# A change to a kernel

A Trainium2 kernel in Tile. Each change is traced through the code before it is run; then its result is given, and at the end why.

## The inputs

From the reference program:

~~~python
D_MODEL = 1024
BATCH = 1
SEQ = 512
DEPTH = 1
D_MIX = D_MODEL
D_RNN = D_MIX // 2
RNN_BLOCKS = 8
RNN_BW = D_RNN // RNN_BLOCKS
CONV_W = 4
RG_C = 8.0
D_ATT = D_MIX - D_RNN
HEAD_DIM = 64
N_HEADS = D_ATT // HEAD_DIM
Q_BLOCK = 128
D_FF = 2816
N_IN = 2 * D_RNN + 3 * D_ATT
EPS = 1e-6
kernel_name = "hybrid_rglru_stickbreaking_macaron"
_drawn_inputs = setup_inputs
def setup_inputs(seed: int = 0) -> dict:
    key = jax.random.key(seed)
    ks = jax.random.split(key, 24)
    f32 = jnp.float32
    def nrm(k, shape, scale):
        return jax.random.normal(k, shape, f32) * scale
    def gain(k, n):
        return 1.0 + 0.02 * jax.random.normal(k, (DEPTH, n), f32)
    a_base = jax.random.uniform(ks[13], (DEPTH, D_RNN), f32, 0.9, 0.999)
    s = a_base ** (1.0 / RG_C)
    rg_lambda = jnp.log(s) - jnp.log1p(-s)
    return {
        "x": nrm(ks[0], (BATCH, SEQ, D_MODEL), 1.0),
        "ffn1_norm": gain(ks[1], D_MODEL),
        "ffn1_w_gate": nrm(ks[2], (DEPTH, D_MODEL, D_FF), D_MODEL ** -0.5),
        "ffn1_w_up": nrm(ks[3], (DEPTH, D_MODEL, D_FF), D_MODEL ** -0.5),
        "ffn1_w_down": nrm(ks[4], (DEPTH, D_FF, D_MODEL), D_FF ** -0.5),
        "mix_norm": gain(ks[5], D_MODEL),
        "w_in": nrm(ks[6], (DEPTH, D_MODEL, N_IN), D_MODEL ** -0.5),
        "conv_w": nrm(ks[7], (DEPTH, CONV_W, D_RNN), CONV_W ** -0.5),
        "conv_b": nrm(ks[8], (DEPTH, D_RNN), 0.01),
        "rg_w_a": nrm(ks[9], (DEPTH, RNN_BLOCKS, RNN_BW, RNN_BW), RNN_BW ** -0.5),
        "rg_b_a": nrm(ks[10], (DEPTH, D_RNN), 0.01),
        "rg_w_x": nrm(ks[11], (DEPTH, RNN_BLOCKS, RNN_BW, RNN_BW), RNN_BW ** -0.5),
        "rg_b_x": nrm(ks[12], (DEPTH, D_RNN), 0.01),
        "rg_lambda": rg_lambda,
        "q_norm": gain(ks[14], HEAD_DIM),
        "k_norm": gain(ks[15], HEAD_DIM),
        "rnn_out_norm": gain(ks[16], D_RNN),
        "attn_out_norm": gain(ks[17], D_ATT),
        "w_out": nrm(ks[18], (DEPTH, D_MIX, D_MODEL), D_MIX ** -0.5),
        "ffn2_norm": gain(ks[19], D_MODEL),
        "ffn2_w_gate": nrm(ks[20], (DEPTH, D_MODEL, D_FF), D_MODEL ** -0.5),
        "ffn2_w_up": nrm(ks[21], (DEPTH, D_MODEL, D_FF), D_MODEL ** -0.5),
        "ffn2_w_down": nrm(ks[22], (DEPTH, D_FF, D_MODEL), D_FF ** -0.5),
    }
def setup_inputs(seed=0):
    import zlib
    import numpy as np
    out = dict(_drawn_inputs(seed))
    spreads = {}
    factors = {'ffn1_norm': 5.355,
     'mix_norm': 2.892,
     'rg_b_a': 64.0,
     'rg_b_x': 64.0,
     'q_norm': 8.0,
     'k_norm': 8.0,
     'rnn_out_norm': 133.124,
     'attn_out_norm': 137.052,
     'ffn2_norm': 30.559,
     'conv_b': 6.765}
    for name, (base, spread) in spreads.items():
        noise = np.random.default_rng([zlib.crc32(name.encode()), seed]).standard_normal(out[name].shape)
        drawn = base * np.exp(spread * noise) if base else spread * noise
        out[name] = __import__('jax').numpy.asarray(drawn.astype(out[name].dtype))
    for name, factor in factors.items():
        out[name] = (out[name] * factor).astype(out[name].dtype)
    return out
~~~

## The kernel

This version passes the check below. Parts that the changes do not touch are left out, as marked.

~~~python
from contextlib import ExitStack, nullcontext
import concourse.bass as bass
import concourse.tile as tile
from concourse import mybir
from concourse.masks import make_identity
from concourse._compat import with_exitstack
F32 = mybir.dt.float32
F32R = mybir.dt.float32r
BF16 = mybir.dt.bfloat16
AF = mybir.ActivationFunctionType
ALU = mybir.AluOpType
PSUM = bass.MemoryType.PSUM
P = 128
T = 512
D = 1024
KD = D // P
DFF = 2816
NF = DFF // P
DR = 512
NJ = DR // P
NB = T // P
HD = 64
NH = 8
EPS = 1e-6
RG_C = 8.0
PLAIN = 6
CHUNKS = [6, 6, 6, 4]
TH = T // 2
WARM = 9
WEIGH = (1, 4, 5, 7, 9, 10, 13, 15, 16, 19)
FILL = (4, 8, 12, 16)
REST = (18, 23, 23)
C_G1, C_GM, C_G2 = 0, 8, 16
C_CW, C_CB, C_BA, C_BX, C_LAM = 24, 40, 44, 48, 52
C_RN, C_AN, C_QN, C_KN = 56, 60, 64, 65
NVEC = 66
@with_exitstack
def hybrid_layer_kernel(
# ... lines 39 to 54 left out
):
    nc = tc.nc
    const = ctx.enter_context(tc.tile_pool(name="const", bufs=1))
    wpool = ctx.enter_context(tc.tile_pool(name="wpool", bufs=3))
    xpool = ctx.enter_context(tc.tile_pool(name="xpool", bufs=1))
    stat = ctx.enter_context(tc.tile_pool(name="stat", bufs=2))
    banks = {}
    def psum(name, **tags):
        if banks:
            banks.pop("stack").close()
        banks["stack"] = ExitStack()
        banks["pool"] = banks["stack"].enter_context(
            tc.tile_pool(name=f"ps_{name}", bufs=1, space=PSUM, reuse_waits="tile")
        )
        banks["tags"] = tags
    def f32(ap):
        return ap.bitcast(F32)
    def bank(name, tag="b"):
        return banks["pool"].tile([P, T], F32, tag=tag, name=name, bufs=banks["tags"][tag])
    mhalf = const.tile([P, 8], F32, tag="mhalf", name="mhalf")
    nc.vector.memset(mhalf, -0.5)
    warm = const.tile([P, 8], F32, tag="warm", name="warm")
    nc.scalar.activation(warm, mhalf, AF.Sigmoid)
    vec = const.tile([P, NVEC], F32, tag="vec", name="vec")
    nc.sync.dma_start(vec, vecs)
    zero = const.tile([P, 1], F32, tag="zero", name="zero")
    nc.vector.memset(zero, 0.0)
    ones = const.tile([P, P], F32, tag="ones", name="ones")
    nc.vector.memset(ones, 1.0)
    ident = const.tile([P, P], F32, tag="ident", name="ident")
    make_identity(nc, ident)
    fut = const.tile([P, P], F32, tag="fut", name="fut")
    nc.vector.memset(fut, 0.0)
    nc.gpsimd.affine_select(
        out=fut, in_=fut, pattern=[[-1, P]], compare_op=ALU.is_gt, fill=-1e30, base=0, channel_multiplier=1
    )
    ident_b = const.tile([P, P], BF16, tag="ident_b", name="ident_b")
    nc.vector.tensor_copy(ident_b, ident)
    fut_b = const.tile([P, P], BF16, tag="fut_b", name="fut_b")
    nc.vector.tensor_copy(fut_b, fut)
    x = [xpool.tile([P, T], F32, tag=f"x{k}", name=f"x{k}") for k in range(KD)]
    def weights(src, name, n=KD * P, rows=1):
        raw = wpool.tile([P, n], F32, tag="wr", name=f"r_{name}")
        nc.sync.dma_start(raw if rows == 1 else raw.rearrange("p (k m) -> p k m", k=rows), src)
        return parts(raw, name, n)
    def parts(raw, name, n):
        hi = wpool.tile([P, n], F32R, tag="wh", name=f"h_{name}", bufs=4)
        nc.scalar.copy(hi, raw)
        lo = wpool.tile([P, n], F32R, tag="wl", name=f"l_{name}", bufs=4)
        nc.vector.tensor_sub(lo, raw, f32(hi))
        return hi, lo
    def weights_early(*args):
        with tc.high_priority(offset=200):
            return weights(*args)
    def mm3(out_, wh, wl, ah, al, start, stop):
        nc.tensor.matmul(out_, wh, ah, start=start, stop=False)
        nc.tensor.matmul(out_, wh, al, start=False, stop=False)
        nc.tensor.matmul(out_, wl, ah, start=False, stop=stop)
    class Normed:
        def __init__(self, name):
            self.name = name
            self.h, self.l = {}, {}
            self.acc = None
        def add(self, xk, gain, j):
            n = self.name
            h = xpool.tile([P, T], F32R, tag="xh", name=f"xh_{n}{j}", bufs=8)
            high = nc.scalar.activation(h, xk, AF.Copy, scale=gain)
            l = xpool.tile([P, T], F32R, tag="xl", name=f"xl_{n}{j}", bufs=8)
            nc.vector.scalar_tensor_tensor(
                l, xk, gain, f32(h), op0=ALU.mult, op1=ALU.subtract
            )
            self.h[j], self.l[j] = h, l
            return high
        def square(self, xk, j, engine=None):
            n = self.name
            if self.acc is None:
                self.acc = stat.tile([P, T], F32, tag="sqa", name=f"sqa_{n}", bufs=1)
                nc.scalar.activation(self.acc, xk, AF.Square)
            else:
                sq = stat.tile([P, T], F32, tag="sq", name=f"sq_{n}{j}")
                nc.scalar.activation(sq, xk, AF.Square)
                (engine or nc.gpsimd).tensor_add(self.acc, self.acc, sq)
        def rsqrt(self, dim, tag="y"):
            n = self.name
            pt = self.pt = bank(f"pst_{n}", tag)
            for b in range(NB):
                self.summed = nc.tensor.matmul(
                    pt[:, b : b + 1],
                    self.acc[:, b * P : (b + 1) * P],
                    ones[:, 0:1],
                    start=True,
                    stop=True,
                )
            m = stat.tile([P, NB], F32, tag="m", name=f"m_{n}")
            nc.vector.tensor_scalar(
                m, pt[:, 0:NB], 1.0 / dim, EPS, op0=ALU.mult, op1=ALU.add
            )
            r = stat.tile([P, NB], F32, tag="r", name=f"r_{n}")
            nc.gpsimd.tensor_tensor(r, m, mhalf[:, 0:NB], op=ALU.pow)
            self.r = r
        def spread(self, same=False):
            n, r = self.name, self.r
            pt = self.pt if same else bank(f"psr_{n}", "y")
            for b in range(NB):
                self.spreading = nc.tensor.transpose(
                    pt[:, b * P : (b + 1) * P], r[:, b : b + 1].to_broadcast([P, P]), ident
                )
            rb = stat.tile([P, T], F32, tag="rb", name=f"rb_{n}", bufs=1)
            nc.scalar.copy(rb, pt)
            self.rb = rb
    B11, B21, B22, T1, T2, T3, T4 = range(7)
    def ffn(name, xn, wg, wu, wd, first, done):
        def products(f, between=None, tag="b"):
            n = f"{name}{f}"
            c = f % 2 * KD * P
            gh, gl = weights(wg[f // 2][:, c : c + KD * P], f"g{n}")
            uh, ul = weights(wu[f // 2][:, c : c + KD * P], f"u{n}")
            pg, pu = (bank(f"{p}{n}", tag) for p in ("pg", "pu"))
            each = ((pg, gh, gl), (pu, uh, ul))
            order = [(e, k) for e in each for k in range(KD)]
            if f == 0:
                order = [(e, k) for k in range(KD) for e in each]
            for i, ((pt, wh, wl), k) in enumerate(order):
                s = slice(k * P, (k + 1) * P)
                mm3(pt, wh[:, s], wl[:, s], xn.h[k], xn.l[k], k == 0, k == KD - 1)
                if between and i == KD - 1:
                    between()
            return pg, pu
        if first:
            ahead = first()
            ahead.append(products(len(ahead), tag="y"))
        else:
            ahead = [products(0), products(1)]
            xn.rsqrt(D)
            ahead.append(products(len(ahead), xn.spread, "y"))
        rb = xn.rb
        with tc.tile_pool(name=f"ffn_{name}", bufs=1, reuse_waits="tile") as fp:
            def flat(ap):
                return ap.rearrange("p c t -> p (c t)")
            def pair_tiles(p):
                n = f"{name}{p}"
                g = fp.tile([P, 4, TH], F32, tag="g", name=f"gg{n}", bufs=2)
                u = fp.tile([P, 4, TH], F32, tag="u", name=f"uu{n}")
                return g, u
            def split(u, p, i):
                n = f"{name}{p}"
                h = fp.tile([P, 2, T], F32R, tag=f"hh{i}", name=f"hh{n}")
                l = fp.tile([P, 2, T], F32R, tag=f"hl{i}", name=f"hl{n}")
                for t in range(2):
                    src = flat(u[:, 2 * t : 2 * t + 2, :])
                    nc.scalar.copy(h[:, t, :], src)
                    nc.vector.tensor_sub(l[:, t, :], src, f32(h[:, t, :]))
                return [(h[:, t, :], l[:, t, :]) for t in range(2)]
            def plain(p, i):
                g, u = pair_tiles(p)
                for t in range(2):
                    f = 2 * p + t
                    if f == len(ahead):
                        ahead.append(products(f))
                    gg, uu = flat(g[:, 2 * t : 2 * t + 2, :]), flat(u[:, 2 * t : 2 * t + 2, :])
                    pg, pu = ahead[f]
                    nc.vector.tensor_mul(gg, pg, rb)
                    nc.scalar.activation(gg, gg, AF.Silu)
                    nc.vector.tensor_mul(uu, pu, rb)
                    last = nc.vector.tensor_mul(uu, uu, gg)
                    if f < PLAIN - 2:
                        plain.last = last
                return split(u, p, i)
            held = {}
            def operands():
                extra = [6]
                def tiles(n):
                    if extra[0]:
                        extra[0] -= 1
                        i = extra[0]
                        return [fp.tile([P, 2, TH], F32R, tag=f"x{c}{i}", name=f"x{c}_{n}") for c in "hl"]
                    return [
                        xpool.tile([P, 2, TH], F32R, tag=f"x{c}", name=f"x{c}_{n}", bufs=8) for c in "hl"
                    ]
                for k in range(KD // 2):
                    n = f"s{name}{k}"
                    b = fp.tile([P, 8, TH], F32, tag="b", name=f"b{n}")
# ... lines 237 to 240 left out
                    nc.vector.tensor_sub(
                        b[:, 4:8:2, :], b[:, 1:4:2, :], b[:, 0:1, :].to_broadcast([P, 2, TH])
                    )
                    for o, t, m in ((5, 4, 3), (7, 5, 2)):
# ... lines 245 to 261 left out
            def matrix(w, c, p):
                n = f"{c}{name}{p}"
                q = 4 * P
                raw = fp.tile([P, 4, q], F32, tag="raw", name=f"r{n}", bufs=3)
                nc.sync.dma_start(raw, w[p].rearrange("p (s w) -> p s w", s=4))
                sums = fp.tile([P, 3, q], F32, tag="sums", name=f"s{n}", bufs=2)
# ... lines 268 to 280 left out
                def get(group):
# ... lines 282 to 284 left out
                    hi = wpool.tile([P, width], F32R, tag="wh", name=f"h_{n}{group}", bufs=4)
                    lo = wpool.tile([P, width], F32R, tag="wl", name=f"l_{n}{group}", bufs=4)
# ... lines 287 to 295 left out
                px, py = (bank(f"p{i}{n}", "b")[:, :TH] for i in "xy")
                def product(pt, group, half, b, start):
                    wh, wl = get(group)
                    for k in range(KD // 2):
                        s = slice((half * 4 + k) * P, (half * 4 + k + 1) * P)
                        bh, bl = held[k, b]
                        for i, (l, r) in enumerate(((wh, bh), (wh, bl), (wl, bh))):
                            nc.tensor.matmul(
                                pt, l[:, s], r, start=start and k == 0 and i == 0,
                                stop=k == KD // 2 - 1 and i == 2, skip_group_check=True,
                            )
# ... lines 307 to 312 left out
            def fast(p, i):
                g, u = pair_tiles(p)
                def keep(o, c):
                    def after(pt):
                        nc.scalar.copy(o[:, c, :], pt)
                    return after
                def add(o, c):
                    def after(pt):
                        nc.vector.tensor_add(o[:, c, :], pt, o[:, c, :])
                    return after
                def last_gate(pt):
                    nc.scalar.activation(g[:, 2, :], pt, AF.Silu, scale=-1.0)
                both = {}
# ... lines 326 to 373 left out
    pt = bank("warm")
    for _ in range(WARM):
        nc.tensor.matmul(pt[:, :P], ones, ones, start=True, stop=True)
    n1 = Normed("a")
    def first_products():
        with tc.tile_pool(name="first", bufs=1, reuse_waits="tile") as fi:
# ... lines 380 to 382 left out
            for i in range(len(ws)):
                raw.append(fi.tile([P, KD * P], F32, tag=f"wr{i}", name=f"first_r{i}"))
                hi.append(fi.tile([P, KD * P], F32R, tag=f"wh{i}", name=f"first_h{i}"))
                lo.append(fi.tile([P, KD * P], F32R, tag=f"wl{i}", name=f"first_l{i}"))
# ... lines 387 to 425 left out
    nm = Normed("m")
    def into(norm, c, squares=True):
        def done(k):
            done.last = norm.add(x[k], vec[:, c + k : c + k + 1], k)
            if squares:
                norm.square(x[k], k)
        return done
# ... lines 433 to 435 left out
    mp = mix.enter_context(tc.tile_pool(name="mix", bufs=2, reuse_waits="tile"))
    lam = vec[:, C_LAM : C_LAM + NJ]
    sm = [mp.tile([P, NJ], F32, tag=f"lam{i}", name=f"lam{i}", bufs=1) for i in range(5)]
# ... lines 439 to 451 left out
    half_c = mp.tile([P, NJ], F32, tag="half_c", name="half_c", bufs=1)
    nc.vector.tensor_scalar_mul(half_c, sm[4], RG_C / 2)
    neg_c = mp.tile([P, NJ], F32, tag="neg_c", name="neg_c", bufs=1)
    nc.vector.tensor_scalar_mul(neg_c, sm[4], -RG_C)
    gq = mp.tile([P, 1], F32, tag="gq", name="gq", bufs=1)
    nc.vector.tensor_scalar_mul(gq, vec[:, C_QN : C_QN + 1], HD**-0.5)
    gk = vec[:, C_KN : C_KN + 1]
    def blockdiag(src, name):
        raw = wpool.tile([P, NJ * P], F32, tag="wr", name=f"bd{name}")
        nc.sync.dma_start(raw, src)
        hi = rp.tile([P, NJ * P], F32R, tag=f"bdh{name}", name=f"bdh{name}", bufs=1)
        nc.scalar.copy(hi, raw)
        lo = rp.tile([P, NJ * P], F32R, tag=f"bdl{name}", name=f"bdl{name}", bufs=1)
        nc.vector.tensor_sub(lo, raw, f32(hi))
        return hi, lo
    def v1(c):
        return vec[:, c : c + 1]
    rnn = ExitStack()
    rp = rnn.enter_context(tc.tile_pool(name="rnn", bufs=1, reuse_waits="tile"))
    tau = rp.tile([P, NJ, T], F32, tag="tau", name="tau")
    dec = rp.tile([P, NJ, T], F32, tag="dec", name="dec")
    ix, gel, conv = [], [], []
    def project(j, between=None):
        ws = [weights_early(w_rg[c], f"{n}{j}") for c, n in ((j, "xr"), (NJ + j, "ga"))]
        pts = [bank(f"p{n}{j}", "y" if (j, n) == (0, "ga") else "b") for n in ("xr", "ga")]
# ... lines 477 to 486 left out
    def convolve(j, pr, pg):
        xr = rp.tile([P, T + 3], F32, tag="xr", name=f"xr{j}")
        nc.vector.memset(xr[:, 0:3], 0.0)
        nc.vector.tensor_mul(xr[:, 3:], pr, nm.rb)
        g = rp.tile([P, T], F32, tag=f"gel{j}", name=f"gel{j}")
        nc.vector.tensor_mul(g, pg, nm.rb)
        xc = rp.tile([P, T], F32, tag="xc", name=f"xc{j}", bufs=2)
# ... lines 494 to 500 left out
        xch = rp.tile([P, T], F32R, tag="xch", name=f"xch{j}", bufs=2)
        nc.scalar.copy(xch, xc)
        xcl = rp.tile([P, T], F32R, tag="xcl", name=f"xcl{j}", bufs=2)
        nc.vector.tensor_sub(xcl, xc, f32(xch))
        conv.append((xc, xch, xcl))
        g2 = rp.tile([P, T], F32, tag="g2", name=f"g2{j}")
# ... lines 507 to 510 left out
        nc.scalar.activation(g2, g2, AF.Sigmoid)
        nc.gpsimd.tensor_mul(g, g, g2)
        gel.append(g)
    def gate(j):
        xc, xch, xcl = conv[j]
        s = slice(j * P, (j + 1) * P)
        pa = bank(f"pa{j}", "y")
        mm3(pa, bah[:, s], bal[:, s], xch, xcl, True, True)
        px = bank(f"px{j}", "y")
        mm3(px, bxh[:, s], bxl[:, s], xch, xcl, True, True)
        nc.scalar.activation(dec[:, j, :], pa, AF.Sigmoid, bias=v1(C_BA + j))
        nc.scalar.activation(tau[:, j, :], dec[:, j, :], AF.Tanh, scale=half_c[:, j : j + 1])
        i = rp.tile([P, T], F32, tag=f"ix{j}", name=f"ix{j}")
        box["gate"] = nc.scalar.activation(i, px, AF.Sigmoid, bias=v1(C_BX + j))
        nc.gpsimd.tensor_mul(i, i, xc)
        ix.append(i)
    yrh, yrl = [], []
    box = {}
    yn = Normed("r")
    def recur():
        with tc.issue_after(box["gate"].ins):
            for j in range(NJ):
                last = nc.scalar.activation(dec[:, j, :], dec[:, j, :], AF.Exp, scale=neg_c[:, j : j + 1])
        with tc.issue_after(last.ins):
            last = nc.scalar.activation(tau, tau, AF.Sqrt)
        with tc.issue_after(last.ins):
            nc.scalar.activation(warm, mhalf, AF.Sigmoid)
        for j in range(NJ):
            nc.vector.tensor_mul(ix[j], ix[j], tau[:, j, :])
            nc.vector.scalar_tensor_tensor(
                ix[j], dec[:, j, :], 1.0, ix[j], op0=ALU.add, op1=ALU.mult
            )
            nc.vector.tensor_tensor_scan(
                tau[:, j, :], dec[:, j, :], ix[j], 0.0, op0=ALU.mult, op1=ALU.add
            )
            nc.vector.tensor_mul(gel[j], gel[j], tau[:, j, :])
            yn.square(gel[j], j, nc.vector)
    def rnn_out():
        yn.spread(same=True)
        for j in range(NJ):
            nc.vector.tensor_mul(gel[j], gel[j], yn.rb)
            h = xpool.tile([P, T], F32R, tag="xh", name=f"yrh{j}", bufs=8)
            nc.scalar.activation(h, gel[j], AF.Copy, scale=v1(C_RN + j))
            l = xpool.tile([P, T], F32R, tag="xl", name=f"yrl{j}", bufs=8)
            nc.vector.scalar_tensor_tensor(
                l, gel[j], v1(C_RN + j), f32(h), op0=ALU.mult, op1=ALU.subtract
            )
            yrh.append(h)
            yrl.append(l)
    qkT = {}
    for n in "qk":
        for p in "hl":
            qkT[n + p] = mp.tile([P, NJ, T], F32R, tag=f"{n}T{p}", name=f"{n}T{p}", bufs=1)
    v = []
    def project_qkv(c, n, between):
        pts = [bank(f"p{n}{b}", "y" if n == "v" and b > 1 else "b") for b in range(NB)]
        done = 0
        for kk in range(KD // 2):
            wh, wl = weights_early(w_qkv[c, kk], f"{n}{kk}")
            ks = (2 * kk, 2 * kk + 1)
            order = [(k, b) for k in ks for b in range(NB)]
            if kk == KD // 2 - 1 or n == "v" and kk == 0:
                order = [(k, b) for b in range(NB) for k in ks]
            for k, b in order:
                t = slice(b * P, (b + 1) * P)
                s = slice((k % 2) * DR, (k % 2 + 1) * DR)
                mm3(pts[b], nm.h[k][:, t], nm.l[k][:, t], wh[:, s], wl[:, s], k == 0, k == KD - 1)
                done += 1
                if done in between:
                    between[done]()
        return pts
    def heads(ap):
        return ap.rearrange("p (h d) -> p h d", h=NH)
    def norm_heads(n, pts):
        nats = []
        for b in range(NB):
            rb = nm.r[:, b : b + 1]
            sq = rp.tile([P, DR], F32, tag="nsq", name=f"nsq{n}{b}", bufs=1)
            nc.scalar.activation(sq, pts[b], AF.Square, scale=rb)
            m = stat.tile([P, NH], F32, tag="m8", name=f"m8{n}{b}")
            nc.vector.tensor_reduce(m, heads(sq), axis=mybir.AxisListType.X, op=ALU.add)
            nc.vector.tensor_scalar(m, m, 1.0 / HD, EPS, op0=ALU.mult, op1=ALU.add)
            r = stat.tile([P, NH], F32, tag="r8", name=f"r8{n}{b}")
            nc.gpsimd.tensor_tensor(r, m, mhalf, op=ALU.pow)
            tag, bufs = ("nat", 3) if n == "q" else (("xch", "xcl")[b % 2], 2)
            nat = rp.tile([P, DR], F32, tag=tag, name=f"nat{n}{b}", bufs=bufs)
            nc.vector.scalar_tensor_tensor(
                heads(nat),
                heads(pts[b]),
                rb,
                r.unsqueeze(2).to_broadcast([P, NH, HD]),
                op0=ALU.mult,
                op1=ALU.mult,
            )
            nats.append(nat)
        return nats
    def turn(n, nats):
        for b, nat in enumerate(nats):
            pt = bank(f"pt{n}{b}")
            for j in range(NJ):
                s = slice(j * P, (j + 1) * P)
                nc.tensor.transpose(pt[:, s], nat[:, s], ident)
            gain = gq if n == "q" else gk
            dh = qkT[n + "h"][:, :, b * P : (b + 1) * P]
            dl = qkT[n + "l"][:, :, b * P : (b + 1) * P]
            src = pt.rearrange("p (j t) -> p j t", j=NJ)
            nc.scalar.activation(dh, src, AF.Copy, scale=gain)
            nc.vector.scalar_tensor_tensor(
                dl, src, gain, f32(dh), op0=ALU.mult, op1=ALU.subtract
            )
    pj = [project(0)]
    nm.rsqrt(D)
    pj.append(project(1, nm.spread))
    bah, bal = blockdiag(bd_a, "a")
    bxh, bxl = blockdiag(bd_x, "x")
    convolve(0, *pj[0])
    convolve(1, *pj[1])
    pq = project_qkv(0, "q", {16: lambda: gate(0), 28: lambda: gate(1)})
    nq = norm_heads("q", pq)
    pj.append(project(2))
    convolve(2, *pj[2])
    turn("q", nq)
    pj.append(project(3, lambda: gate(2)))
    convolve(3, *pj[3])
    def gate_and_recur():
        gate(3)
        recur()
    pk = project_qkv(1, "k", {8: gate_and_recur})
    nk = norm_heads("k", pk)
    pv = project_qkv(
        2, "v", {9: lambda: yn.rsqrt(DR, "b"), 13: rnn_out, 27: lambda: turn("k", nk)}
    )
    for b in range(NB):
        rb = nm.r[:, b : b + 1]
        v.append(mp.tile([P, DR], F32, tag=f"v{b}", name=f"v{b}", bufs=1))
        nc.scalar.activation(v[b], pv[b], AF.Copy, scale=rb)
    rnn.close()
    psum("att", z=4, w=3, y=1)
    def project_out(k, c, yh, yl, tag, ws, after=None):
        wh, wl = ws
        pt = bank(f"po{c}_{k}", tag)
        with tc.issue_after(after.ins) if after else nullcontext():
            for j in range(NJ):
                s = slice(j * P, (j + 1) * P)
                mm3(pt, wh[:, s], wl[:, s], yh[j], yl[j], j == 0, j == NJ - 1)
        tmp = pt
        if c:
            tmp = ap.tile([P, T], F32, tag="yo", name=f"yo{c}_{k}", bufs=2)
            nc.vector.tensor_mul(tmp, pt, na.rb)
        nc.vector.tensor_add(x[k], tmp, x[k])
    def weights_out(k, c, n):
        src = w_out[k : k + n, :, c * DR : (c + 1) * DR].rearrange("k p m -> p k m")
        wh, wl = weights_early(src, f"o{c}_{k}", n * DR, n)
        return [[p[:, i * DR : (i + 1) * DR] for p in (wh, wl)] for i in range(n)]
    W = 3 * P
    with tc.tile_pool(name="att", bufs=2, reuse_waits="tile") as ap:
        beta = {}
        yah, yal = [], []
        na = Normed("t")
        def weigh(qbs, pair):
            pzs = [bank(f"pz{qbs[0]}_{h}", "z") for h in pair]
            col = 0
            parts = []
            for qb in qbs:
                n = (qb + 1) * P
                nn = max(n, 256)
                parts.append((col, n))
                both = None
                for a, b in (("qh", "kh"), ("qh", "kl"), ("ql", "kh")):
                    with tc.issue_after(both.ins) if both else nullcontext():
                        for pz, h in zip(pzs, pair):
                            j, rows = h // 2, slice((h % 2) * HD, (h % 2 + 1) * HD)
                            both = nc.tensor.matmul(
                                pz[:, col : col + nn],
                                qkT[a][rows, j, qb * P : (qb + 1) * P],
                                qkT[b][rows, j, :nn],
                                start=a + b == "qhkh",
                                stop=False,
                            )
                for pz in pzs:
                    nc.tensor.matmul(pz[:, col + n - P : col + n], ident_b, fut_b, start=False, stop=True)
                col += n
            for pz, h in zip(pzs, pair):
                u = f"{qbs[0]}_{h}"
                s = ap.tile([P, T], F32, tag="s", name=f"s{u}")
                nc.scalar.activation(s[:, :col], pz[:, :col], AF.Sigmoid, scale=-1.0)
                be = ap.tile([P, T], F32, tag="be", name=f"be{u}", bufs=5)
                nc.scalar.activation(be[:, :col], pz[:, :col], AF.Sigmoid)
                rest = ap.tile([P, T], F32, tag="rest", name=f"rest{u}")
                for c, n in parts:
                    nc.vector.tensor_tensor_scan(
                        rest[:, c : c + n - 1][:, ::-1],
                        s[:, c + 1 : c + n][:, ::-1],
                        zero.to_broadcast([P, n - 1]),
                        1.0,
                        op0=ALU.mult,
                        op1=ALU.max,
                    )
                for c, n in parts:
                    w = be[:, c : c + n - 1]
                    nc.vector.tensor_mul(w, w, rest[:, c : c + n - 1])
                beta[qbs, h] = be
        def turn_weights(qbs, h, wt):
            be = beta.pop((qbs, h))
            pw = bank(f"pw{qbs[0]}_{h}", "w")
            nb = sum(qb + 1 for qb in qbs)
            for b in range(nb):
                turned = nc.tensor.transpose(
                    pw[:, b * P : (b + 1) * P], be[:, b * P : (b + 1) * P], ident
                )
            turns.append(turned)
            c = 0
            for qb in qbs:
                n = qb + 1
                src = pw[:, c * P : (c + n) * P].rearrange("p (b q) -> p b q", b=n)
                first = max(qb - 2, 0) * P
                q = slice(qb * P - first, (qb + 1) * P - first)
                nc.scalar.copy(wt[:, first : first + 4 * W].rearrange("p (b q) -> p b q", b=4)[:, :n, q], src)
                c += n
        def attend(pair, py, ws):
            for b in range(NB):
                for i, h in enumerate(pair):
                    nc.tensor.matmul(
                        py[i * HD : (i + 1) * HD, b * P :],
                        v[b][:, h * HD : (h + 1) * HD],
                        ws[i][:, b * W + b * P : b * W + T],
                        start=b == 0,
                        stop=b == NB - 1,
                    )
        def take(j, py):
            gain = v1(C_AN + j)
            h = xpool.tile([P, T], F32R, tag="xh", name=f"yah{j}", bufs=8)
            nc.scalar.activation(h, py, AF.Copy, scale=gain)
            l = xpool.tile([P, T], F32R, tag="xl", name=f"yal{j}", bufs=8)
            nc.vector.scalar_tensor_tensor(l, py, gain, f32(h), op0=ALU.mult, op1=ALU.subtract)
            yah.append(h)
            yal.append(l)
            na.square(py, j)
        pairs = [(h, h + 1) for h in range(0, NH, 2)]
        units = []
        for pair in pairs:
            units += [((3,), pair), ((2,), pair), ((1, 0), pair)]
        turns = []
        steps, fresh = 0, iter(units)
        def ahead():
            unit = next(fresh, None)
            if unit:
                weigh(*unit)
        ahead()
        ahead()
        project_out(0, 0, yrh, yrl, "w", *weights_out(0, 0, 1))
        todo = 1
        for j, pair in enumerate(pairs):
            ws = []
            for h in pair:
                ws.append(ap.tile([P, 4 * W + P], F32, tag="wt", name=f"wt{h}", bufs=4))
            for qbs in ((3,), (2,), (1, 0)):
                for h, w in zip(pair, ws):
                    turn_weights(qbs, h, w)
                    if steps in WEIGH:
                        ahead()
                    if steps in FILL:
                        project_out(todo, 0, yrh, yrl, "z", *weights_out(todo, 0, 1))
                        todo += 1
                    steps += 1
            py = bank(f"py{j}", "y")
            attend(pair, py, ws)
            take(j, py)
        na.rsqrt(DR)
        na.spread()
        for k, step in zip(range(todo, KD), REST):
            project_out(k, 0, yrh, yrl, "z", *weights_out(k, 0, 1), turns[step])
        n2 = Normed("b")
        done = into(n2, C_G2, squares=False)
        for k in range(KD):
            after = None if k < 2 else na.summed if k == 2 else na.spreading
            if k % 2 == 0:
                two = weights_out(k, 1, 2)
            project_out(k, 1, yah, yal, "zw"[k % 2], two[k % 2], after)
            done(k)
        with tc.issue_after(done.last.ins):
            for k in range(KD):
                n2.square(x[k], k)
    mix.close()
    psum("ffn_b", b=4, y=4)
    ffn("b", n2, wg2, wu2, wd2, None, None)
    banks["stack"].close()
_INS = [
    "xT", "vecs", "wg1", "wu1", "wd1", "w_rg", "w_qkv", "bd_a", "bd_x", "w_out", "wg2", "wu2", "wd2",
]
def _layout(x, ffn1_norm, ffn1_w_gate, ffn1_w_up, ffn1_w_down, mix_norm, w_in,
# ... lines 802 to 805 left out
    def cols(v):
        return np.asarray(v).reshape(-1, P).T
    def by_block(w):
        k, n = w.shape
        return w.reshape(k // P, P, n // P, P).transpose(2, 1, 0, 3).reshape(n // P, P, k)
    def by_pairs(w):
        o = by_block(w).reshape(NF, P, KD, P)
        o = np.concatenate([o[:, :, 0::2], o[:, :, 1::2]], axis=2).reshape(NF, P, KD * P)
        o = np.concatenate([o[1::2], o[0::2]], axis=2)
        b = by_block(w)
        o[: PLAIN // 2] = np.concatenate([b[0:PLAIN:2], b[1:PLAIN:2]], axis=2)
        return o
    w = np.asarray(w_in)[0]
    qkv = w[:, 2 * DR :].reshape(KD // 2, 2, P, 3, DR).transpose(3, 0, 2, 1, 4)
    vecs = np.concatenate(
        [
# ... lines 822 to 824 left out
            cols(np.tile(np.asarray(q_norm[0]), 2)), cols(np.tile(np.asarray(k_norm[0]), 2)),
# ... lines 826 to 828 left out
    def blockdiag(b):
        b = np.asarray(b)[0]
        o = np.zeros((P, NJ, P), b.dtype)
        for n in range(2 * NJ):
            r = (n % 2) * HD
            o[r : r + HD, n // 2, r : r + HD] = b[n]
        return o.reshape(P, NJ * P)
    a = {
        "xT": np.asarray(x)[0].T.reshape(KD, P, T).transpose(1, 0, 2),
        "vecs": vecs,
        "w_rg": by_block(w[:, : 2 * DR]),
        "w_qkv": qkv.reshape(3, KD // 2, P, 2 * DR),
        "bd_a": blockdiag(rg_w_a),
        "bd_x": blockdiag(rg_w_x),
# ... lines 843 to 851 left out
def kernel(**inputs):
# ... lines 853 to 855 left out
    laid = _layout(**inputs)
    nc = bacc.Bacc("TRN2", target_bir_lowering=False, num_devices=1)
    arrays, args = {}, []
    for name in _INS:
        a = laid[name]
        arrays[f"in_{name}"] = a
        args.append(nc.dram_tensor(f"in_{name}", a.shape, mybir.dt.from_np(a.dtype), kind="ExternalInput").ap())
    args.append(nc.dram_tensor("out_yT", (P, KD, T), F32, kind="ExternalOutput").ap())
    with tile.TileContext(nc, schedule_with_timeline_sim=True) as tc:
        hybrid_layer_kernel(tc, *args)
    r = run_bass_kernel_spmd(nc, [arrays], core_ids=[0])
# ... lines 867 to 869 left out
~~~

## The check

Each version is built for the chip and then run in the instruction-level simulator with its race detector on. The run must end, and the outputs must be finite and agree with the reference within bounds. A version can fail by a data race, a semaphore race, a deadlock, NaN or inf, wrong values, a read of memory that it has not written, or a refusal by the build. The simulator fills memory that was never written with NaN and refuses most reads of bytes that still belong to an earlier tile. Tile gives a tile its slot at its first write; tiles of one tag take their slots in the order in which the code first writes them, while other ready work may be reordered; a deadlock over slots is found when the kernel is built. The race detector takes semaphore waits and drains, with what follows from them, as order. Queue order serves between TensorE's matmuls and transposes, except in the row-tile case below; on another engine it does not order a compute instruction's write after an earlier compute instruction's read, whatever the distance. It also counts as data races, when nothing orders them, two engines on one PSUM bank and 32-partition quadrant, reads included; two matmuls from different row tiles of one tiling mode into one bank and quadrant; and two Pool instructions in which different Q7 cores both read or both write the same 16 partitions, the cores being counted from each operand's start partition. A wait on an engine's compute instruction covers its earlier compute instructions. Most reads of SBUF or PSUM bytes last written under another tensor's name are refused, padding included.

## Change 1, to the kernel above

~~~diff
--- before.py
+++ after.py
@@ -27,9 +27,7 @@
 CHUNKS = [6, 6, 6, 4]
 TH = T // 2
 WARM = 9
-WEIGH = (1, 4, 5, 7, 9, 10, 13, 15, 16, 19)
-FILL = (4, 8, 12, 16)
-REST = (18, 23, 23)
+STEPS = "ZFZFZWZFWZWFZWZPWZFWZWZPWZFWZWPWWFPF"
 C_G1, C_GM, C_G2 = 0, 8, 16
 C_CW, C_CB, C_BA, C_BX, C_LAM = 24, 40, 44, 48, 52
 C_RN, C_AN, C_QN, C_KN = 56, 60, 64, 65
@@ -88,10 +86,14 @@
     nc.gpsimd.affine_select(
         out=fut, in_=fut, pattern=[[-1, P]], compare_op=ALU.is_gt, fill=-1e30, base=0, channel_multiplier=1
     )
-    ident_b = const.tile([P, P], BF16, tag="ident_b", name="ident_b")
-    nc.vector.tensor_copy(ident_b, ident)
-    fut_b = const.tile([P, P], BF16, tag="fut_b", name="fut_b")
-    nc.vector.tensor_copy(fut_b, fut)
+    halves_b = []
+    for src, n in ((ident, "ident_b"), (fut, "fut_b")):
+        t = const.tile([P, 2, P], BF16, tag=n, name=n)
+        for half in range(2):
+            for to in range(2):
+                nc.vector.tensor_copy(t[to * HD : (to + 1) * HD, half, :], src[half * HD : (half + 1) * HD, :])
+        halves_b.append(t)
+    ident_b, fut_b = halves_b
     x = [xpool.tile([P, T], F32, tag=f"x{k}", name=f"x{k}") for k in range(KD)]
     def weights(src, name, n=KD * P, rows=1):
         raw = wpool.tile([P, n], F32, tag="wr", name=f"r_{name}")
@@ -109,7 +111,7 @@
     def mm3(out_, wh, wl, ah, al, start, stop):
         nc.tensor.matmul(out_, wh, ah, start=start, stop=False)
         nc.tensor.matmul(out_, wh, al, start=False, stop=False)
-        nc.tensor.matmul(out_, wl, ah, start=False, stop=stop)
+        return nc.tensor.matmul(out_, wl, ah, start=False, stop=stop)
     class Normed:
         def __init__(self, name):
             self.name = name
@@ -638,7 +640,7 @@
     pk = project_qkv(1, "k", {8: gate_and_recur})
     nk = norm_heads("k", pk)
     pv = project_qkv(
-        2, "v", {9: lambda: yn.rsqrt(DR, "b"), 13: rnn_out, 27: lambda: turn("k", nk)}
+        2, "v", {9: lambda: yn.rsqrt(DR, "b"), 13: rnn_out, 22: lambda: turn("k", nk)}
     )
     for b in range(NB):
         rb = nm.r[:, b : b + 1]
@@ -652,7 +654,7 @@
         with tc.issue_after(after.ins) if after else nullcontext():
             for j in range(NJ):
                 s = slice(j * P, (j + 1) * P)
-                mm3(pt, wh[:, s], wl[:, s], yh[j], yl[j], j == 0, j == NJ - 1)
+                project_out.last = mm3(pt, wh[:, s], wl[:, s], yh[j], yl[j], j == 0, j == NJ - 1)
         tmp = pt
         if c:
             tmp = ap.tile([P, T], F32, tag="yo", name=f"yo{c}_{k}", bufs=2)
@@ -664,79 +666,105 @@
         return [[p[:, i * DR : (i + 1) * DR] for p in (wh, wl)] for i in range(n)]
     W = 3 * P
     with tc.tile_pool(name="att", bufs=2, reuse_waits="tile") as ap:
-        beta = {}
         yah, yal = [], []
         na = Normed("t")
+        marks = {}
+        for qbs in ((3,), (2,), (1, 0)):
+            w = sum(qb + 1 for qb in qbs) * P
+            m = ap.tile([P, 2 * w], F32, tag=f"m{qbs[0]}", name=f"marks{qbs[0]}", bufs=1)
+            nc.gpsimd.memset(m, 0.0)
+            for head in range(2):
+                c = head * w
+                for qb in qbs:
+                    c += (qb + 1) * P
+                    if c < 2 * w:
+                        nc.gpsimd.memset(m[:, c - 1 : c], 1.0)
+            marks[qbs] = m
+        last = []
+        def step():
+            return tc.issue_after(last[-1].ins) if last else nullcontext()
         def weigh(qbs, pair):
             pzs = [bank(f"pz{qbs[0]}_{h}", "z") for h in pair]
             col = 0
-            parts = []
             for qb in qbs:
                 n = (qb + 1) * P
                 nn = max(n, 256)
-                parts.append((col, n))
-                both = None
                 for a, b in (("qh", "kh"), ("qh", "kl"), ("ql", "kh")):
-                    with tc.issue_after(both.ins) if both else nullcontext():
-                        for pz, h in zip(pzs, pair):
-                            j, rows = h // 2, slice((h % 2) * HD, (h % 2 + 1) * HD)
+                    with step():
+                        for i, h in enumerate(pair):
+                            rows = slice(i * HD, (i + 1) * HD)
                             both = nc.tensor.matmul(
-                                pz[:, col : col + nn],
-                                qkT[a][rows, j, qb * P : (qb + 1) * P],
-                                qkT[b][rows, j, :nn],
+                                pzs[i][:, col : col + nn],
+                                qkT[a][rows, h // 2, qb * P : (qb + 1) * P],
+                                qkT[b][rows, h // 2, :nn],
                                 start=a + b == "qhkh",
                                 stop=False,
                             )
-                for pz in pzs:
-                    nc.tensor.matmul(pz[:, col + n - P : col + n], ident_b, fut_b, start=False, stop=True)
+                    last.append(both)
+                for half in range(2):
+                    with step():
+                        for i in range(2):
+                            rows = slice(i * HD, (i + 1) * HD)
+                            both = nc.tensor.matmul(
+                                pzs[i][:, col + n - P : col + n],
+                                ident_b[rows, half, :],
+                                fut_b[rows, half, :],
+                                start=False,
+                                stop=half == 1,
+                            )
+                    last.append(both)
                 col += n
-            for pz, h in zip(pzs, pair):
-                u = f"{qbs[0]}_{h}"
-                s = ap.tile([P, T], F32, tag="s", name=f"s{u}")
-                nc.scalar.activation(s[:, :col], pz[:, :col], AF.Sigmoid, scale=-1.0)
-                be = ap.tile([P, T], F32, tag="be", name=f"be{u}", bufs=5)
-                nc.scalar.activation(be[:, :col], pz[:, :col], AF.Sigmoid)
-                rest = ap.tile([P, T], F32, tag="rest", name=f"rest{u}")
-                for c, n in parts:
-                    nc.vector.tensor_tensor_scan(
-                        rest[:, c : c + n - 1][:, ::-1],
-                        s[:, c + 1 : c + n][:, ::-1],
-                        zero.to_broadcast([P, n - 1]),
-                        1.0,
-                        op0=ALU.mult,
-                        op1=ALU.max,
-                    )
-                for c, n in parts:
-                    w = be[:, c : c + n - 1]
-                    nc.vector.tensor_mul(w, w, rest[:, c : c + n - 1])
-                beta[qbs, h] = be
-        def turn_weights(qbs, h, wt):
-            be = beta.pop((qbs, h))
-            pw = bank(f"pw{qbs[0]}_{h}", "w")
+            u = f"{qbs[0]}_{pair[0]}"
+            s = ap.tile([P, 2, col], F32, tag="s", name=f"s{u}")
+            be = ap.tile([P, 2, col], F32, tag="be", name=f"be{u}", bufs=3)
+            rest = ap.tile([P, 2, col], F32, tag="rest", name=f"rest{u}", bufs=1)
+            for i in range(2):
+                nc.scalar.activation(s[:, i, :], pzs[i][:, :col], AF.Sigmoid, scale=-1.0)
+            for i in range(2):
+                nc.scalar.activation(be[:, i, :], pzs[i][:, :col], AF.Sigmoid)
+            flat = [t.rearrange("p h c -> p (h c)") for t in (s, be, rest)]
+            n = 2 * col - 1
+            nc.vector.tensor_tensor_scan(
+                flat[2][:, :n][:, ::-1],
+                flat[0][:, 1:][:, ::-1],
+                marks[qbs][:, 1:][:, ::-1],
+                1.0,
+                op0=ALU.mult,
+                op1=ALU.max,
+            )
+            nc.vector.tensor_mul(flat[1][:, :n], flat[1][:, :n], flat[2][:, :n])
+            return be
+        def turn_weights(qbs, be, ws):
             nb = sum(qb + 1 for qb in qbs)
-            for b in range(nb):
-                turned = nc.tensor.transpose(
-                    pw[:, b * P : (b + 1) * P], be[:, b * P : (b + 1) * P], ident
-                )
-            turns.append(turned)
-            c = 0
-            for qb in qbs:
-                n = qb + 1
-                src = pw[:, c * P : (c + n) * P].rearrange("p (b q) -> p b q", b=n)
-                first = max(qb - 2, 0) * P
-                q = slice(qb * P - first, (qb + 1) * P - first)
-                nc.scalar.copy(wt[:, first : first + 4 * W].rearrange("p (b q) -> p b q", b=4)[:, :n, q], src)
-                c += n
+            pws = [bank(f"pw{qbs[0]}_{i}", "w") for i in range(2)]
+            for i, (pw, wt) in enumerate(zip(pws, ws)):
+                with step():
+                    for b in range(nb):
+                        turned = nc.tensor.transpose(
+                            pw[:, b * P : (b + 1) * P], be[:, i, b * P : (b + 1) * P], ident
+                        )
+                last.append(turned)
+                c = 0
+                for qb in qbs:
+                    n = qb + 1
+                    src = pw[:, c * P : (c + n) * P].rearrange("p (b q) -> p b q", b=n)
+                    first = max(qb - 2, 0) * P
+                    q = slice(qb * P - first, (qb + 1) * P - first)
+                    to = wt[:, first : first + 4 * W].rearrange("p (b q) -> p b q", b=4)[:, :n, q]
+                    nc.scalar.copy(to, src)
+                    c += n
         def attend(pair, py, ws):
             for b in range(NB):
-                for i, h in enumerate(pair):
-                    nc.tensor.matmul(
-                        py[i * HD : (i + 1) * HD, b * P :],
-                        v[b][:, h * HD : (h + 1) * HD],
-                        ws[i][:, b * W + b * P : b * W + T],
-                        start=b == 0,
-                        stop=b == NB - 1,
-                    )
+                with step():
+                    for i, h in enumerate(pair):
+                        both = nc.tensor.matmul(
+                            py[i * HD : (i + 1) * HD, b * P :],
+                            v[b][:, h * HD : (h + 1) * HD],
+                            ws[i][:, b * W + b * P : b * W + T],
+                            start=b == 0,
+                            stop=b == NB - 1,
+                        )
+                last.append(both)
         def take(j, py):
             gain = v1(C_AN + j)
             h = xpool.tile([P, T], F32R, tag="xh", name=f"yah{j}", bufs=8)
@@ -747,39 +775,30 @@
             yal.append(l)
             na.square(py, j)
         pairs = [(h, h + 1) for h in range(0, NH, 2)]
-        units = []
-        for pair in pairs:
-            units += [((3,), pair), ((2,), pair), ((1, 0), pair)]
-        turns = []
-        steps, fresh = 0, iter(units)
-        def ahead():
-            unit = next(fresh, None)
-            if unit:
-                weigh(*unit)
-        ahead()
-        ahead()
-        project_out(0, 0, yrh, yrl, "w", *weights_out(0, 0, 1))
-        todo = 1
-        for j, pair in enumerate(pairs):
-            ws = []
-            for h in pair:
-                ws.append(ap.tile([P, 4 * W + P], F32, tag="wt", name=f"wt{h}", bufs=4))
-            for qbs in ((3,), (2,), (1, 0)):
-                for h, w in zip(pair, ws):
-                    turn_weights(qbs, h, w)
-                    if steps in WEIGH:
-                        ahead()
-                    if steps in FILL:
-                        project_out(todo, 0, yrh, yrl, "z", *weights_out(todo, 0, 1))
-                        todo += 1
-                    steps += 1
-            py = bank(f"py{j}", "y")
-            attend(pair, py, ws)
-            take(j, py)
+        units = [(qbs, pair) for pair in pairs for qbs in ((3,), (2,), (1, 0))]
+        scored, turned, ws, done_f, done_p = [], 0, {}, 0, 0
+        for what in STEPS:
+            if what == "Z":
+                scored.append(weigh(*units[len(scored)]))
+            elif what == "W":
+                qbs, pair = units[turned]
+                if pair not in ws:
+                    ws[pair] = [ap.tile([P, 4 * W + P], F32, tag="wt", name=f"wt{h}", bufs=4) for h in pair]
+                turn_weights(qbs, scored[turned], ws[pair])
+                turned += 1
+            elif what == "F":
+                w = weights_out(done_f, 0, 1)
+                with step():
+                    project_out(done_f, 0, yrh, yrl, "z", *w)
+                last.append(project_out.last)
+                done_f += 1
+            else:
+                py = bank(f"py{done_p}", "y")
+                attend(pairs[done_p], py, ws[pairs[done_p]])
+                take(done_p, py)
+                done_p += 1
         na.rsqrt(DR)
         na.spread()
-        for k, step in zip(range(todo, KD), REST):
-            project_out(k, 0, yrh, yrl, "z", *weights_out(k, 0, 1), turns[step])
         n2 = Normed("b")
         done = into(n2, C_G2, squares=False)
         for k in range(KD):
~~~

### Trace

1. Hunks in order.
- Constants: `STEPS` replaces `WEIGH`, `FILL`, `REST`.
- `const`: `ident_b` and `fut_b` become `[P, 2, P]` bf16, four copies each, two of which shift partitions.
- `mm3` returns its last matmul.
- `turn("k", nk)` moves from product 27 to 22 (tag "b").
- `project_out.last` is recorded.
- Pool `att`: new `marks` (tags m3, m2, m1) and `step()`. `weigh` masks with 64-row matmuls, `s`/`be`/`rest` hold both heads (bufs 2/3/1), and there is one scan. `turn_weights` takes two "w" banks. `attend` runs under `step()`.
- The driver loop follows `STEPS`; the `REST` loop goes.

2. Constants. `t[to*HD:(to+1)*HD, half, :]` receives `src[half*HD:(half+1)*HD, :]`, and the four copies cover the tile under its own name. Two copies read partitions 0-63 and write 64-127, or the reverse. The Trainium skill, "VectorE: DVE Perf Modes", treats inputs and outputs starting in different quadrants as cases that run. The compiler's refusal and the hang both concern two SBUF inputs that start apart, and these copies have one input.

3. Mask value. Head i uses `ident_b[rows, half, :]` and `fut_b[rows, half, :]`, both starting at partition 64i. Each matmul adds ident[half rows]ᵀ @ fut[half rows], so the two halves sum to the full `fut`. With `channel_multiplier=1`, `pattern=[[-1, P]]` and `is_gt`, key j ≥ p gets -1e30, so column 127 of the diagonal block is masked for every query.

4. Do two row tiles share a bank? Row tile i writes only `pzs[i]`, scores and mask alike. A reused "z" slot is rewritten only after release by its ScalarE or VectorE reader, which itself waited on the earlier matmuls.
Written-bits for unit (1,0): qb=1 writes columns 0:256, masked at 128:256 and stopped. Then qb=0 starts at 256:512, clearing bits but keeping data, and its mask at 256:384 adds onto bits that "qhkh" has just set. That is the traced order, which Tile keeps on TensorE for matmuls into one bank of one tile.

5. Is `marks` off by one? The scan gives rest[t] = max(s[t+1]·rest[t+1], marks[t+1]) for t = 2·col−2 down to 0. The mark sits at `c - 1`, so the reset lands on rest[c−2], not rest[c−1].
- Unit (3,): w=512, mark at 511, c=1024 skipped. rest[510]=1, and the old value was s[511]·1 = sigmoid(+1e30) = 1 by step 3, so they match.
- rest[511] = s[512]·rest[512] carries the other head's product. It is finite and multiplies be[511] = sigmoid(−1e30) = 0.
- The top end starts from 1.0, giving rest[1022] = s[1023] = 1.
- Unit (1,0): w=384, marks at 255, 383, 639, with 768 skipped; each is the last column of a diagonal block.
- Unit (2,): mark at 383.
The offset is harmless. All three operands have 2w−1 elements and start at partition 0. `rest` is written and read on `[:n]` only, and `be[2col−1]` keeps its ScalarE value.

6. Pool memsets. `memset(m, 0.0)` and the column memsets all start at partition 0, so each Q7 core writes its own 16 partitions in both. The zero fill covers all of `m` before the scan reads it, and Tile tracks that dependency.

7. `STEPS` by position: Z at 1,3,5,7,10,13,15,18,21,23,26,29 (12 units); W at 6,9,11,14,17,20,22,25,28,30,32,33 (12); F at 2,4,8,12,19,27,34,36 (8 = KD); P at 16,24,31,35 (4). Every Wn follows Zn. P1..P4 follow W3 (11), W6 (20), W9 (28) and W12 (33). F covers k=0..7, which replaces the removed `REST` loop. The ordering edges on `turns[step]` go with that loop and carried no data.

8. Slot deadlock under the forced TensorE order?
- - `be` bufs=3: it is enough that W(n−3) comes earlier than Zn. Z4 7>6, Z5 10>9, Z6 13>11, Z7 15>14, Z8 18>17, Z9 21>20, Z10 23>22, Z11 26>25, Z12 29>28. All hold.
- `wt` bufs=4: pair 2 starts at W7 (22) after P1 (16); pair 3 starts at W10 (30) after P2 (24).
- `s` is freed by the scan and `rest` by the multiply, which needs only `be`.
- "z"=4: Z1, F1, Z2 want five banks, and Z1's are freed by its sigmoids with no later matmul needed.
- "w"=3: two per W, freed by `nc.scalar.copy(to, src)`.
- "xh"/"xl" bufs=8: four `yrh` plus four `yah`. `n2.add` needs a `yrh` slot, freed by F8, which precedes it.
- "y"=1: `take` frees `py` before the next P and before `na.rsqrt`.
No cycle forms.

9. `turn("k")` at 22. The bank counts of this phase are left out. `project_qkv(1, "k")` accumulates four "b" banks together, so b ≥ 4. At 22 `pv[0]` and `pv[1]` hold two. `yn.pt` is freed by the `rb` copy issued at 13, and each `pt` by its `dh`/`dl` writes. None of these waits on later v products, and `nk` is produced earlier.

10. SBUF in bytes per partition, tiles padded to 32.
- `att`: wt 4×6656=26624, yo 4096, s 8192, be 12288, rest 4096, marks 4096+3072+3072=10240; sum 65536.
- `rnn`, closed before `att` opens: tau 8192, dec 8192, xr 2080, gel 8192, xc/xch/xcl 12288, g2 2048, ix 8192, bd 8192, nsq 2048, nat 6144; sum 65568, so `att` stays 32 below it.
- const 2944 (up 512), wpool 45056 at 1024-wide tiles, xpool 49152, stat 8448, mix 41216; sum 146816.
With `rnn` the total is 212384. The Trainium skill, "SBUF — State Buffer", gives about 208 KiB usable, about 212,800, so about 400 bytes remain. The `width` in `get` and parts of the ffn and first pools are left out, so those totals cannot be formed; they also carry the 512 extra bytes.

11. `step()` takes `last[-1].ins`, always a matmul or transpose, and `mm3` now returns one for `project_out.last`. The edges touch TensorE only. `turn_weights` reads `be[:, i, b*P:(b+1)*P]` with nb·P = col, within bounds, and the `wt` indexing is unchanged.

12. Weighing. No certain fault appeared. The riskiest new access is the joint scan reading `marks[qbs][:, 1:]` across head and block borders. It is closed by `fill=-1e30` with `is_gt`, which makes each marked column s=1, be=0. The remaining risks are a refusal for space, with a margin of about 400 bytes and unseen pools, and then a refusal of the partition-shifting copies. The version is expected to pass.

Verdict before the run: it passes the check (chance of passing: 80 in 100).

### Result

The version passed the check. It also gave the right result on a Trainium2 chip.

## Why change 1 passed

A near version failed with a data race:

~~~text
PsumBankConflict: PSUM bank conflict (core 0): PE WRITE(pz3_0_4618) and the earlier PE WRITE(pz3_0_4618) both use PSUM bank 0, partitions 0-31, and nothing orders them: the earlier instruction is PE instruction #2737 and engine PE is only synchronized with PE instructions through #2711. PSUM collision: two Tensor Engine matmuls from different row tiles (stationary operands at SBUF partitions 0 and 64, tiling mode 64x128) write the same PSUM bank quadrant (partitions 0-127 and 0-127) without ordering. The PE array runs different row tiles of one tiling mode concurrently; on trn2 this is NRT error 1004 (PSUM_COLLISION) at 4 or more fp32 columns per matmul and silently wrong sums at 1-2 columns [cut]
~~~

From that version to this one:

~~~diff
--- before.py
+++ after.py
@@ -87,8 +87,12 @@
         out=fut, in_=fut, pattern=[[-1, P]], compare_op=ALU.is_gt, fill=-1e30, base=0, channel_multiplier=1
     )
-    ident_b = const.tile([P, P], BF16, tag="ident_b", name="ident_b")
-    nc.vector.tensor_copy(ident_b, ident)
-    fut_b = const.tile([P, P], BF16, tag="fut_b", name="fut_b")
-    nc.vector.tensor_copy(fut_b, fut)
+    halves_b = []
+    for src, n in ((ident, "ident_b"), (fut, "fut_b")):
+        t = const.tile([P, 2, P], BF16, tag=n, name=n)
+        for half in range(2):
+            for to in range(2):
+                nc.vector.tensor_copy(t[to * HD : (to + 1) * HD, half, :], src[half * HD : (half + 1) * HD, :])
+        halves_b.append(t)
+    ident_b, fut_b = halves_b
     x = [xpool.tile([P, T], F32, tag=f"x{k}", name=f"x{k}") for k in range(KD)]
     def weights(src, name, n=KD * P, rows=1):
@@ -701,9 +705,9 @@
                     with step():
                         for i in range(2):
-                            rows = slice((i + half) % 2 * HD, (i + half) % 2 * HD + HD)
+                            rows = slice(i * HD, (i + 1) * HD)
                             both = nc.tensor.matmul(
                                 pzs[i][:, col + n - P : col + n],
-                                ident_b[rows, :],
-                                fut_b[rows, :],
+                                ident_b[rows, half, :],
+                                fut_b[rows, half, :],
                                 start=False,
                                 stop=half == 1,
~~~

The weakest place is the split causal mask in `weigh`. It is added by 64-row matmuls whose stationary operand starts at SBUF partition 0 or 64, so they belong to different row tiles. The Trainium skill, "PSUM — Partial Sum Buffer", states that two row tiles may not write one bank at once and that software must keep them apart. Under the check, queue order does not cover this case, and `step()` adds only queue order.

The near version used `rows = slice((i + half) % 2 * HD, ...)`. Bank `pzs[0]` then received the scores and half 0 from partition 0 and half 1 from partition 64. The message reports this: two writes to `pz3_0`, "stationary operands at SBUF partitions 0 and 64, tiling mode 64x128". The message names only the tile; in that code the half 1 mask matmul is the last write into `pz3_0` and the only one from partition 64.

This version uses `rows = slice(i * HD, (i + 1) * HD)`, so all five matmuls of a block into `pzs[i]` start at partition 64i. The `[P, 2, P]` copies in `halves_b` make that possible by placing both halves of `ident` and `fut` on both partition ranges. The original kernel was safe because its mask matmuls were 128-row, of another tiling mode than the 64-row scores, and the scores into one `pz` all start at one partition.

The trace in hindsight. The forecast was right. Step 4 decided it, "Row tile i writes only `pzs[i]`", with step 3 showing the operands at partition 64i. Step 12 ranked the joint scan as the riskiest access; the near version shows that the mask's row tile was the place that broke.

Step 8 holds for only four of the eight `n2.add` calls: the other four need `yah` slots, freed by the last `project_out(k, 1, ...)`, as before the change. The `STEPS` positions, the mark columns and the sums 65536, 65568, 146816 and 212384 recount as written.

Step 9 rested on left-out bank counts, and step 10 on the left-out `width` and pool lines and on assumed padding. The result settles both open doubts: the build found space, and the partition-shifting copies were accepted and gave the right result on the chip.

To carry over. When a change splits a 128-row matmul into 64-row matmuls that accumulate in PSUM, list the stationary operand's start partition for every write into each bank; writes of one tiling mode into one bank and quadrant need a single row tile unless a wait or a drain orders them, since TensorE queue order does not separate row tiles.
